# A change to a kernel

A Trainium2 kernel in Tile for eight cores. Each change is traced through the code before it is run; then its result is given, and at the end why.

## The inputs

From the reference program:

~~~python
D_MODEL = 1024
BATCH = 1
SEQ = 256
DEPTH = 4
N_MIXERS = 3
FOX_HEADS = 16
FOX_HEAD_DIM = D_MODEL // FOX_HEADS
Q_BLOCK = 128
S5_GROUP = 16
S5_GROUPS = D_MODEL // S5_GROUP
S5_STATE = 64
SCAN_CHUNK = 128
POOL_WINDOWS = (2, 4, 8, 16)
POOL_GROUP = D_MODEL // len(POOL_WINDOWS)
D_FF = ((8 * D_MODEL + 3 * 256 - 1) // (3 * 256)) * 256
DN_ALPHA = (2.0 * DEPTH) ** 0.25
DN_BETA = (8.0 * DEPTH) ** -0.25
LN_EPS = 1e-5
N_FOX = (DEPTH + 2) // 3
N_S5 = (DEPTH + 1) // 3
N_POOL = DEPTH // 3
kernel_name = "fox_s5_pool_interleaved_deepnorm"
_drawn_inputs = setup_float32
def setup_float32(seed: int = 0) -> dict:
    key = jax.random.key(0)
    ks = jax.random.split(key, 32)
    f32 = jnp.float32
    def nrm(k, shape, sc):
        return jax.random.normal(k, shape, f32) * sc
    d = D_MODEL
    a_im_base = math.pi * jnp.arange(S5_STATE, dtype=f32)
    return {
        "x": nrm(ks[0], (BATCH, SEQ, d), 1.0),
        "ln_g": 1.0 + nrm(ks[1], (DEPTH, 2, d), 0.02),
        "ln_b": nrm(ks[2], (DEPTH, 2, d), 0.02),
        "fox_w_qkv": nrm(ks[3], (N_FOX, d, 3 * d), d ** -0.5),
        "fox_w_f": nrm(ks[4], (N_FOX, d, FOX_HEADS), 0.1 * d ** -0.5),
        "fox_b_f": jax.random.uniform(ks[5], (N_FOX, FOX_HEADS), f32, 1.0, 6.0),
        "fox_w_o": nrm(ks[6], (N_FOX, d, d), DN_BETA * d ** -0.5),
        "s5_w_in": nrm(ks[7], (N_S5, d, d), d ** -0.5),
        "s5_a_re": -0.5 + nrm(ks[8], (N_S5, S5_GROUPS, S5_STATE), 0.01),
        "s5_a_im": a_im_base + nrm(ks[9], (N_S5, S5_GROUPS, S5_STATE), 0.01),
        "s5_log_dt": jax.random.uniform(ks[10], (N_S5, S5_GROUPS), f32, math.log(1e-3), math.log(1e-1)),
        "s5_b_re": nrm(ks[11], (N_S5, S5_GROUPS, S5_STATE, S5_GROUP), (2 * S5_GROUP) ** -0.5),
        "s5_b_im": nrm(ks[12], (N_S5, S5_GROUPS, S5_STATE, S5_GROUP), (2 * S5_GROUP) ** -0.5),
        "s5_c_re": nrm(ks[13], (N_S5, S5_GROUPS, S5_GROUP, S5_STATE), S5_STATE ** -0.5),
        "s5_c_im": nrm(ks[14], (N_S5, S5_GROUPS, S5_GROUP, S5_STATE), S5_STATE ** -0.5),
        "s5_d": nrm(ks[15], (N_S5, d), 1.0),
        "s5_w_glu": nrm(ks[16], (N_S5, d, 2 * d), DN_BETA * d ** -0.5),
        "s5_b_glu": nrm(ks[17], (N_S5, 2 * d), 0.02),
        "pool_w_in": nrm(ks[18], (N_POOL, d, d), d ** -0.5),
        "pool_w_grp": nrm(ks[19], (N_POOL, len(POOL_WINDOWS), POOL_GROUP, POOL_GROUP), POOL_GROUP ** -0.5),
        "pool_scale": 1.0 + nrm(ks[20], (N_POOL, d), 0.02),
        "pool_w_out": nrm(ks[21], (N_POOL, d, d), DN_BETA * d ** -0.5),
        "ffn_w1": nrm(ks[22], (DEPTH, d, D_FF), d ** -0.5),
        "ffn_w3": nrm(ks[23], (DEPTH, d, D_FF), d ** -0.5),
        "ffn_w2": nrm(ks[24], (DEPTH, D_FF, d), DN_BETA * D_FF ** -0.5),
    }
def setup_float32(seed=0):
    import zlib
    import numpy as np
    out = dict(_drawn_inputs(seed))
    spreads = {}
    factors = {'fox_w_f': 37.087,
     's5_a_re': 64.0,
     's5_a_im': 64.0,
     's5_log_dt': 64.0,
     's5_b_re': 64.0,
     's5_b_im': 64.0,
     's5_c_re': 64.0,
     's5_c_im': 64.0,
     's5_b_glu': 28.294,
     'pool_scale': 76.324}
    for name, (base, spread) in spreads.items():
        noise = np.random.default_rng([zlib.crc32(name.encode()), seed]).standard_normal(out[name].shape)
        drawn = base * np.exp(spread * noise) if base else spread * noise
        out[name] = __import__('jax').numpy.asarray(drawn.astype(out[name].dtype))
    for name, factor in factors.items():
        out[name] = (out[name] * factor).astype(out[name].dtype)
    return out
def setup_inputs():
    return {k: jnp.asarray(v).astype(jnp.bfloat16) for k, v in setup_float32(0).items()}
~~~

## The kernel

This version passes the check below. Parts that the changes do not touch are left out, as marked.

~~~python
import math
import numpy as np
from concourse import bass, mybir
BF = mybir.dt.bfloat16
F32 = mybir.dt.float32
AF = mybir.ActivationFunctionType
ALU = mybir.AluOpType
AX = mybir.AxisListType
ALPHA = 8.0 ** 0.25
EPS = 1e-5
NEG = -1e30
def input_shard_spec():
    a = ("core_a", "core_b", "hbm")
    return {
        "ln_g": (None, None, a),
        "ln_b": (None, None, a),
        "fox_w_f": (None, None, a),
        "fox_b_f": (None, a),
        "fox_w_o": (None, None, a),
        "s5_w_in": (None, None, a),
        "s5_a_re": (None, a, None),
        "s5_a_im": (None, a, None),
# ... lines 23 to 33 left out
    }
def _band_tables():
    t = np.arange(256)
    out = np.zeros((4, 256, 256), np.float32)
    for g in range(4):
        w = 2 << g
        s = t[:, None]
        tt = t[None, :]
        inside = (s <= tt) & (s > tt - w)
        out[g] = inside / np.minimum(tt + 1, w) - (s == tt)
    return out
def kernel(tc, ins, outs):
    nc = tc.nc
    G = [list(range(8))]
    x = ins["x"]
    MT = [(0, 128), (128, 128), (256, 96)]
# ... lines 50 to 57 left out
    band_dram = nc.inline_tensor(_band_tables().astype(bf))
# ... lines 59 to 61 left out
    mg_dram = nc.inline_tensor(m2.reshape(128, 128))
    kk_dram = nc.inline_tensor(np.broadcast_to(np.arange(65, dtype=np.float32), (128, 65)).copy())
    pid = nc.partition_id()
    with tc.sbuf_pool(name="w", bufs=1) as wp, tc.sbuf_pool(name="t", bufs=2) as tp, tc.psum_pool(name="ps", bufs=1) as pp:
        cnt = [0]
        def psum(tag, bufs, shape=(128, 512), dt=F32):
            cnt[0] += 1
            return pp.tile(list(shape), dt, name=f"ps{tag}{cnt[0]}", tag=tag, bufs=bufs)
        def pA():
            return psum("A", 3)
        def pB():
            return psum("B", 2)
        def pC():
            return psum("C", 2)
        def pT():
            return psum("D", 1, (128, 1024), BF)
        def tmp(shape, dt, tag, bufs=2):
            cnt[0] += 1
            return tp.tile(list(shape), dt, name=f"{tag}{cnt[0]}", tag=tag, bufs=bufs)
        def wt(shape, dt, name):
            return wp.tile(list(shape), dt, name=name)
        cst = wt([128, 512], BF, "cst")
        nc.sync.dma_start(out=cst[:], in_=cdram[:, :])
        ident, ntri, nones, maskneg = (cst[:, 128 * i : 128 * i + 128] for i in range(4))
        xs = tmp([128, 2, 1024], BF, "big", 1)
        nc.sync.dma_start(out=xs[:], in_=x[0].rearrange("(h p) d -> p h d", p=128))
        wq, wf, bfr, wo = [], [], [], []
        for i in range(2):
            wq.append(wt([128, 8, 3, 128], BF, f"wq{i}"))
            wf.append(wt([128, 8, 2], BF, f"wf{i}"))
            bfr.append(wt([128, 2], BF, f"bfr{i}"))
            wo.append(wt([128, 8, 128], BF, f"wo{i}"))
        def load_fox(i):
            for q in range(3):
                nc.sync.dma_start(
                    out=wq[i][:, :, q, :],
                    in_=ins["fox_w_qkv"][i].rearrange("(p j) c -> p j c", j=8)[:, :, bass.ds(pid * 128 + q * 1024, 128)],
                )
            nc.sync.dma_start(out=wf[i][:], in_=ins["fox_w_f"][i].rearrange("(p j) c -> p j c", j=8))
            nc.sync.dma_start(out=bfr[i][:], in_=ins["fox_b_f"][i : i + 1].partition_broadcast(128) if False else ins["fox_b_f"][i : i + 1, :].broadcast_to([128, 2]))
            nc.sync.dma_start(out=wo[i][:], in_=ins["fox_w_o"][i].rearrange("(p j) c -> p j c", j=8))
        w1 = [wt([128, 8, 352], BF, f"w1_{i}") for i in range(4)]
        w3 = [wt([128, 8, 352], BF, f"w3_{i}") for i in range(4)]
        w2 = [wt([128, 3, 1024], BF, f"w2_{i}") for i in range(4)]
        def load_ffn(i):
            nc.sync.dma_start(out=w1[i][:], in_=ins["ffn_w1"][i].rearrange("(p j) c -> p j c", j=8))
            nc.sync.dma_start(out=w3[i][:], in_=ins["ffn_w3"][i].rearrange("(p j) c -> p j c", j=8))
            nc.sync.dma_start(out=w2[i][:, 0:2, :], in_=ins["ffn_w2"][i][0:256, :].rearrange("(k p) c -> p k c", p=128))
            nc.sync.dma_start(out=w2[i][0:96, 2, :], in_=ins["ffn_w2"][i][256:352, :])
        load_fox(0)
        xo = wt([128, 2, 128], BF, "xo")
        nc.sync.dma_start(out=xo[:], in_=x[0].rearrange("(h p) d -> p h d", p=128)[:, :, bass.ds(pid * 128, 128)])
        gbrow = wt([128, 2, 8, 128], BF, "gbrow")
        nc.sync.dma_start(out=gbrow[:, 0, :, :], in_=ins["ln_g"][:, :, :].rearrange("l s d -> (l s) d").rearrange("(o a) d -> o a d", o=1).broadcast_to([128, 8, 128]))
        nc.sync.dma_start(out=gbrow[:, 1, :, :], in_=ins["ln_b"][:, :, :].rearrange("l s d -> (l s) d").rearrange("(o a) d -> o a d", o=1).broadcast_to([128, 8, 128]))
        gb16 = wt([16, 128], BF, "gb16")
        nc.sync.dma_start(out=gb16[0:8, :], in_=ins["ln_g"][:, :, :].rearrange("l s d -> (l s) d"))
        nc.sync.dma_start(out=gb16[8:16, :], in_=ins["ln_b"][:, :, :].rearrange("l s d -> (l s) d"))
        load_ffn(0)
        win5 = wt([128, 8, 128], BF, "win5")
        nc.sync.dma_start(out=win5[:], in_=ins["s5_w_in"][0].rearrange("(p j) c -> p j c", j=8))
        par = {}
        for nm in ("s5_a_re", "s5_a_im"):
            par[nm] = wt([128, 4], BF, nm)
            nc.sync.dma_start(out=par[nm][:], in_=ins[nm][0].rearrange("(gp g2) p -> (g2 p) gp", g2=2))
        par["dt"] = wt([128, 4], BF, "logdt")
        for g2 in range(2):
            nc.sync.dma_start(
                out=par["dt"][64 * g2 : 64 * g2 + 64, :],
                in_=ins["s5_log_dt"][0:1, :].rearrange("o (gp g2) -> o g2 gp", g2=2)[:, g2, :].broadcast_to([64, 4]),
            )
        for nm in ("s5_b_re", "s5_b_im"):
            par[nm] = wt([128, 4, 16], BF, nm)
            nc.sync.dma_start(out=par[nm][:], in_=ins[nm][0].rearrange("(gp g2) p c -> (g2 p) gp c", g2=2))
        for nm in ("s5_c_re", "s5_c_im"):
            par[nm] = wt([128, 2, 64], BF, nm)
            for g2 in range(2):
                nc.sync.dma_start(out=par[nm][:, g2, :], in_=ins[nm][0].rearrange("g c p -> (g c) p"))
        dsk = wt([128, 1], BF, "dsk")
        nc.sync.dma_start(out=dsk[:], in_=ins["s5_d"][0:1, :].rearrange("o d -> d o"))
        mgm = wt([128, 128], F32, "mgm")
        nc.sync.dma_start(out=mgm[:], in_=mg_dram[:, :])
        kk = wt([128, 65], F32, "kk")
        nc.sync.dma_start(out=kk[:], in_=kk_dram[:, :])
        wglu = wt([128, 8, 2, 128], BF, "wglu")
        bglu = wt([128, 2, 128], BF, "bglu")
        for q in range(2):
            nc.sync.dma_start(
                out=wglu[:, :, q, :],
                in_=ins["s5_w_glu"][0].rearrange("(p j) c -> p j c", j=8)[:, :, bass.ds(pid * 128 + q * 1024, 128)],
            )
            nc.sync.dma_start(out=bglu[:, q, :], in_=ins["s5_b_glu"][0:1, bass.ds(pid * 128 + q * 1024, 128)].broadcast_to([128, 128]))
        load_ffn(1)
        winp = wt([128, 8, 128], BF, "winp")
        nc.sync.dma_start(out=winp[:], in_=ins["pool_w_in"][0].rearrange("(p j) c -> p j c", j=8))
        band = wt([128, 2, 256], BF, "band")
        nc.sync.dma_start(out=band[:], in_=band_dram[bass.ds(pid // 2, 1), :, :].rearrange("o (k p) t -> p (o k) t", p=128))
        wgrp = tmp([128, 4, 2, 256], BF, "big", 1)
        nc.sync.dma_start(out=wgrp[:], in_=ins["pool_w_grp"][0].rearrange("g (k p) d -> p g k d", p=128))
        wout = wt([128, 8, 128], BF, "wout")
        nc.sync.dma_start(out=wout[:], in_=ins["pool_w_out"][0].rearrange("(k p) c -> p k c", p=128))
        psc = wt([128, 8], BF, "psc")
        nc.sync.dma_start(out=psc[:], in_=ins["pool_scale"][0].rearrange("(k p) -> p k", p=128))
        load_ffn(2)
        load_fox(1)
        load_ffn(3)
        ah = [None, None]
        x0 = [wt([128, 8, 128], BF, f"x0_{h}") for h in range(2)]
        for h in range(2):
            tt = pT()
            for k in range(8):
                nc.tensor.transpose(tt[:, k * 128 : k * 128 + 128], xs[:, h, k::8], ident)
# ... lines 174 to 177 left out
        negh = wt([128, 1], F32, "negh")
        nc.vector.memset(negh[:], -0.5)
        gbcol = wt([128, 16], F32, "gbcol")
        t_ = pT()
        nc.tensor.transpose(t_[:, 0:16], gb16[:, :], ident[0:16, 0:16])
        nc.vector.tensor_copy(gbcol[:], t_[:, 0:16])
        def pack(name, n):
            return [[wt([128, 8, 128], BF, f"{name}{i}_{h}") for h in range(2)] for i in range(n)]
        hT = pack("hT", 4) * 2
        ex = pack("ex", 2) * 2
        rc = pack("rc", 2) * 2
        sr = [[wt([128, 8, 2], F32, f"sr{i}_{h}") for h in range(2)] for i in range(8)]
# ... lines 190 to 193 left out
        PJ = "R (a j) f -> S (R a) j f"
        NAT = "R p f -> S p R f"
        def gather(dst, src, pat):
            sem = cc.sems[nsem[0]]
            nsem[0] += 1
            kw = {"sizes": {"j": 8}} if "j" in pat else {}
            inc = cc.remote_dma_broadcast_einops(dst[:], src[:], remote_sem=sem, repeat=pat, **kw)
            cc.wait_inc(sem, inc, acquire=[dst[:]])
        def alltoall(dst, src):
            sem = cc.sems[nsem[0]]
            nsem[0] += 1
            inc = cc.remote_dma_broadcast_einops(dst[:], src[:], remote_sem=sem, rearrange="R p S f -> S p R f")
            cc.wait_inc(sem, inc, acquire=[dst[:]])
        def ln(st, h, zps):
            zsb = tmp([128, 128], F32, "zsb", 3)
            sq = tmp([128, 128], F32, "sq", 1)
            s2 = tmp([128, 2], F32, "s2", 3)
            nc.vector.scalar_tensor_tensor(out=zsb[:], in0=zps, scalar=1.0, in1=ah[h][:], op0=ALU.mult, op1=ALU.add, accum_out=s2[:, 0:1])
            nc.scalar.activation(out=sq[:], in_=zsb[:], func=AF.Square, accum_out=s2[:, 1:2])
            gather(sr[st][h], s2, NAT)
            sm = tmp([128, 2], F32, "sm", 3)
            mu = tmp([128, 4], F32, "mu", 3)
            nc.vector.tensor_reduce(out=sm[:], in_=sr[st][h][:].rearrange("p r k -> p k r"), axis=AX.X, op=ALU.add)
            nc.vector.tensor_scalar(out=mu[:, 0:1], in0=sm[:, 0:1], scalar1=1.0 / 1024, scalar2=None, op0=ALU.mult)
            nc.vector.scalar_tensor_tensor(out=mu[:, 1:2], in0=mu[:, 0:1], scalar=1.0, in1=mu[:, 0:1], op0=ALU.mult, op1=ALU.mult)
            nc.vector.scalar_tensor_tensor(out=mu[:, 2:3], in0=sm[:, 1:2], scalar=1.0 / 1024, in1=mu[:, 1:2], op0=ALU.mult, op1=ALU.subtract)
            nc.vector.tensor_scalar(out=mu[:, 2:3], in0=mu[:, 2:3], scalar1=EPS, scalar2=None, op0=ALU.add)
            nc.gpsimd.tensor_tensor(out=mu[:, 3:4], in0=mu[:, 2:3], in1=negh[:], op=ALU.pow)
            zh = tmp([128, 128], BF, "zh", 3)
            nc.vector.tensor_scalar(out=zh[:], in0=zsb[:], scalar1=mu[:, 0:1], scalar2=mu[:, 3:4], op0=ALU.subtract, op1=ALU.mult)
            t1 = tmp([128, 128], F32, "t1", 2)
            if st == 7:
                nc.vector.tensor_tensor(out=t1[:], in0=zh[:], in1=gbrow[:, 0, st, :], op=ALU.mult)
                ho = tmp([128, 128], BF, "ho", 2)
                nc.vector.tensor_tensor(out=ho[:], in0=t1[:], in1=gbrow[:, 1, st, :], op=ALU.add)
                gather(hT[st][h], ho, NAT)
                nc.sync.dma_start(out=outs[0][0][h * 128 : h * 128 + 128, :], in_=hT[st][h][:].rearrange("p r f -> p (r f)"))
                return
            tt = pT()
            nc.tensor.transpose(tt[:, 0:128], zh[:], ident)
            hs = tmp([128, 128], BF, "hs", 3)
            nc.scalar.activation(out=hs[:], in_=tt[:, 0:128], func=AF.Identity, scale=gbcol[:, st : st + 1], bias=gbcol[:, 8 + st : 9 + st])
            gather(hT[st][h], hs, PJ)
            nc.vector.tensor_tensor(out=t1[:], in0=zh[:], in1=gbrow[:, 0, st, :], op=ALU.mult)
            nc.vector.tensor_tensor(out=t1[:], in0=t1[:], in1=gbrow[:, 1, st, :], op=ALU.add)
            a_ = tmp([128, 128], F32, f"ah{h}", 2)
            nc.vector.tensor_scalar(out=a_[:], in0=t1[:], scalar1=ALPHA, scalar2=None, op0=ALU.mult)
            ah[h] = a_
        def ffn(i, h):
            hin = hT[2 * i][h]
            hid = tmp([128, 3, 128], BF, "hid", 2)
            for m, (m0, mn) in enumerate(MT):
                ps = pA()
                for k in range(8):
                    nc.tensor.matmul(ps[0:mn, 0:128], lhsT=w1[i][:, k, m0 : m0 + mn], rhs=hin[:, k, :], start=k == 0, stop=k == 7)
                for k in range(8):
                    nc.tensor.matmul(ps[0:mn, 128:256], lhsT=w3[i][:, k, m0 : m0 + mn], rhs=hin[:, k, :], start=k == 0, stop=k == 7)
                s = tmp([128, 128], F32, "silu", 3)
                nc.scalar.activation(out=s[0:mn, :], in_=ps[0:mn, 0:128], func=AF.Silu)
                nc.vector.tensor_tensor(out=hid[0:mn, m, :], in0=s[0:mn, :], in1=ps[0:mn, 128:256], op=ALU.mult)
            y = tmp([128, 8, 128], BF, "y", 2)
            for n in range(2):
                ps = pB()
                for k, (m0, mn) in enumerate(MT):
                    nc.tensor.matmul(ps[:], lhsT=hid[0:mn, k, :], rhs=w2[i][0:mn, k, n * 512 : n * 512 + 512], start=k == 0, stop=k == 2)
                dst = y[:, n * 4 : n * 4 + 4, :].rearrange("p s f -> p (s f)")
                if n == 0:
                    nc.scalar.copy(out=dst, in_=ps[:])
                else:
                    nc.vector.tensor_copy(dst, ps[:])
            alltoall(rc[i][h], y)
            zp = pC()
            for r in range(8):
                nc.tensor.matmul(zp[:, 0:128], lhsT=ident, rhs=rc[i][h][:, r, :], start=r == 0, stop=r == 7)
            ln(2 * i + 1, h, zp[:, 0:128])
        fk, fv, fl = {}, {}, {}
        def fox(i, layer, h, hin):
# ... lines 271 to 310 left out
            for e in range(2):
                S = pA()
# ... lines 313 to 320 left out
                P = tmp([128, 256], BF, "P", 3)
# ... lines 322 to 327 left out
                PT = tmp([128, 256], BF, "PT", 3)
# ... lines 329 to 335 left out
            for e in range(2):
                for b in range(h + 1):
                    nc.tensor.matmul(po[:, 0:128], lhsT=fv[i][b][:, e, :], rhs=pe[e][:, b * 128 : b * 128 + 128], start=n == 0, stop=n == tot - 1)
                    n += 1
            o = tmp([128, 128], BF, "osb", 2)
            nc.vector.tensor_copy(o[:], po[:, 0:128])
            gather(ex[layer][h], o, PJ)
            zp = pC()
            for k in range(8):
                nc.tensor.matmul(zp[:, 0:128], lhsT=ex[layer][h][:, k, :], rhs=wo[i][:, k, :], start=k == 0, stop=k == 7)
            ln(2 * layer, h, zp[:, 0:128])
        TWO_PI = 2 * math.pi
        MAGIC = 12582912.0
        def s5_params():
            V = nc.vector
            P4 = lambda n: wt([128, 4], F32, n)
            are, aim, dt = P4("are"), P4("aim"), P4("dtt")
            V.tensor_copy(are[:], par["s5_a_re"][:])
# ... lines 354 to 358 left out
            nc.scalar.activation(out=mag[:], in_=ard[:], func=AF.Exp)
            def reduce_angle(dst, src, shift, scratch):
                V.tensor_scalar(out=dst, in0=src, scalar1=shift, scalar2=None, op0=ALU.add)
                V.tensor_scalar(out=scratch, in0=dst, scalar1=1.0 / TWO_PI, scalar2=MAGIC, op0=ALU.mult, op1=ALU.add)
                V.tensor_scalar(out=scratch, in0=scratch, scalar1=-MAGIC, scalar2=None, op0=ALU.add)
                V.scalar_tensor_tensor(out=dst, in0=scratch, scalar=-6.28125, in1=dst, op0=ALU.mult, op1=ALU.add)
                V.scalar_tensor_tensor(out=dst, in0=scratch, scalar=-(TWO_PI - 6.28125), in1=dst, op0=ALU.mult, op1=ALU.add)
                V.tensor_scalar(out=dst, in0=dst, scalar1=3.141592, scalar2=-3.141592, op0=ALU.min, op1=ALU.max)
# ... lines 367 to 409 left out
            bb = lambda t: t[:].rearrange("p (g o) -> p g o", o=1).broadcast_to([128, 4, 16])
            def cmul(outr, outi, sr_, si_, xr, xi, u1):
                V.tensor_tensor(out=outr, in0=xr, in1=bb(sr_), op=ALU.mult)
                V.tensor_tensor(out=u1, in0=xi, in1=bb(si_), op=ALU.mult)
                V.tensor_tensor(out=outr, in0=outr, in1=u1, op=ALU.subtract)
                V.tensor_tensor(out=outi, in0=xi, in1=bb(sr_), op=ALU.mult)
                V.tensor_tensor(out=u1, in0=xr, in1=bb(si_), op=ALU.mult)
                V.tensor_tensor(out=outi, in0=outi, in1=u1, op=ALU.add)
            BL = wt([128, 4, 2, 4, 16], F32, "BL")
# ... lines 419 to 423 left out
            BD = wt([128, 4, 2, 128], BF, "BD")
# ... lines 425 to 432 left out
            BT = wt([128, 4, 2, 128], BF, "BT")
# ... lines 434 to 438 left out
            CR = wt([128, 2, 128], F32, "CR")
# ... lines 440 to 444 left out
            KA = wt([128, 5, 2, 128], BF, "KA")
# ... lines 446 to 463 left out
            KL = wt([128, 4, 128], BF, "KL")
# ... lines 465 to 474 left out
            df = wt([128, 1], F32, "df")
            V.tensor_copy(df[:], dsk[:])
            V.scalar_tensor_tensor(out=KL[:, 0, :], in0=ident, scalar=df[:], in1=KL[:, 0, :], op0=ALU.mult, op1=ALU.add)
            up = wt([128, 4, 4, 64], BF, "s5up")
            nc.gpsimd.memset(up[:], 0.0)
            return dict(ang=ang, scr=scr, up=up, M4=M4, sinT=sinT, cosT=cosT, BT=BT, KA=KA, KL=KL)
        def s5():
            V = nc.vector
            layer = 1
            u = wt([128, 4, 64], BF, "s5u")
            up = s5p["up"]
            for h in range(2):
                ps = pA()
                for k in range(8):
                    nc.tensor.matmul(ps[:, 0:128], lhsT=win5[:, k, :], rhs=hT[1][h][:, k, :], start=k == 0, stop=k == 7)
                V.tensor_copy(u[:, :, 32 * h : 32 * h + 32], ps[:, 0:128].rearrange("p (n s) -> p s n", s=4))
                for gp in range(4):
                    sl = slice(32 * gp, 32 * gp + 32)
                    dst, src = up[sl, :, gp, 32 * h : 32 * h + 32], ps[sl, 0:128].rearrange("p (n s) -> p s n", s=4)
                    if gp % 2:
                        V.tensor_copy(dst, src)
                    else:
                        nc.scalar.copy(out=dst, in_=src)
            X = [pA(), pA()]
            for r in range(2):
                for s in range(4):
                    nc.tensor.matmul(X[r][:, 0:256], lhsT=s5p["BT"][:, 3 - s, r, :], rhs=up[:, s, :, :].rearrange("p g n -> p (g n)"), start=s == 0, stop=s == 3)
            cosT, sinT = s5p["cosT"], s5p["sinT"]
            c1, s1 = cosT[:, :, 1:65], sinT[:, :, 1:65]
            c0, s0 = cosT[:, :, 0:64], sinT[:, :, 0:64]
# ... lines 505 to 523 left out
            E = [wt([128, 4, 64], BF, f"E{r}") for r in range(2)]
# ... lines 525 to 530 left out
            Y = pA()
            for t in range(4):
                for s in range(t + 1):
                    nc.tensor.matmul(Y[:, t * 64 : t * 64 + 64], lhsT=s5p["KL"][:, t - s, :], rhs=u[:, s, :], start=s == 0, stop=False, skip_group_check=True)
                for gp in range(4):
                    sl = slice(32 * gp, 32 * gp + 32)
                    for r in range(2):
                        nc.tensor.matmul(Y[sl, t * 64 : t * 64 + 64], lhsT=s5p["KA"][:, t + 1, r, sl], rhs=E[r][:, gp, :], start=False, stop=r == 1, tile_position=(0, 32 * gp), skip_group_check=True)
            for h in range(2):
                ge = tmp([128, 128], BF, "ge", 2)
                nc.scalar.activation(
                    out=ge[:].rearrange("p (n s) -> p s n", s=4),
                    in_=Y[:, 0:256].rearrange("p (s n) -> p s n", s=4)[:, :, 32 * h : 32 * h + 32],
                    func=AF.Gelu_apprx_tanh,
                )
                gather(ex[layer][h], ge, PJ)
                pg = pB()
                for k in range(8):
                    nc.tensor.matmul(pg[:, 0:256], lhsT=ex[layer][h][:, k, :], rhs=wglu[:, k, :, :].rearrange("p a b -> p (a b)"), start=k == 0, stop=k == 7)
                vg = tmp([128, 256], F32, "vg", 2)
                V.tensor_tensor(out=vg[:], in0=pg[:, 0:256], in1=bglu[:].rearrange("p a b -> p (a b)"), op=ALU.add)
                sg = tmp([128, 128], F32, "sg", 2)
                nc.scalar.activation(out=sg[:], in_=vg[:, 128:256], func=AF.Tanh, scale=0.5)
                V.scalar_tensor_tensor(out=sg[:], in0=sg[:], scalar=1.0, in1=vg[:, 0:128], op0=ALU.add, op1=ALU.mult)
                V.tensor_scalar(out=sg[:], in0=sg[:], scalar1=0.5, scalar2=None, op0=ALU.mult)
                ln(2 * layer, h, sg[:])
        def pool_params():
            V = nc.vector
            pscf = wt([128, 8], F32, "pscf")
            V.tensor_copy(pscf[:], psc[:])
            wos = wt([128, 8, 128], BF, "wos")
            for k in range(8):
                V.tensor_scalar(out=wos[:, k, :], in0=wout[:, k, :], scalar1=pscf[:, k : k + 1], scalar2=None, op0=ALU.mult)
            weff = wt([128, 8, 128], BF, "weff")
            for g in range(4):
                wT = tmp([128, 2, 2, 128], BF, "wgT", 2)
                tt = pT()
                for kc in range(2):
                    for kd in range(2):
                        nc.tensor.transpose(tt[:, (kd * 2 + kc) * 128 : (kd * 2 + kc) * 128 + 128], wgrp[:, g, kc, kd * 128 : kd * 128 + 128], ident)
                nc.scalar.copy(out=wT[:].rearrange("p a b c -> p (a b c)"), in_=tt[:, 0:512])
                pw = pC()
                for kc in range(2):
                    for kd in range(2):
                        nc.tensor.matmul(pw[:, kc * 128 : kc * 128 + 128], lhsT=wT[:, kd, kc, :], rhs=wos[:, g * 2 + kd, :], start=kd == 0, stop=kd == 1)
                V.tensor_copy(weff[:, 2 * g : 2 * g + 2, :].rearrange("p a b -> p (a b)"), pw[:, 0:256])
            return weff
        pu = [wt([128, 128], BF, f"pu{h}") for h in range(2)]
        def pool(h):
            layer = 2
            ps = pA()
            for k in range(8):
                nc.tensor.matmul(ps[:, 0:128], lhsT=hT[3][h][:, k, :], rhs=winp[:, k, :], start=k == 0, stop=k == 7)
            nc.vector.tensor_copy(pu[h][:], ps[:, 0:128])
            pm = pA()
            for b in range(h + 1):
                nc.tensor.matmul(pm[:, 0:128], lhsT=pu[b][:], rhs=band[:, b, h * 128 : h * 128 + 128], start=b == 0, stop=b == h)
            m = tmp([128, 128], BF, "pm", 2)
            nc.scalar.copy(out=m[:], in_=pm[:, 0:128])
            gather(ex[layer][h], m, NAT)
            zp = pC()
            for k in range(8):
                nc.tensor.matmul(zp[:, 0:128], lhsT=ex[layer][h][:, k, :], rhs=weff[:, k, :], start=k == 0, stop=k == 7)
            ln(2 * layer, h, zp[:, 0:128])
        for h in range(2):
            fox(0, 0, h, x0[h])
        s5p = s5_params()
        for h in range(2):
            ffn(0, h)
        s5()
        weff = pool_params()
        for h in range(2):
            ffn(1, h)
        for h in range(2):
            pool(h)
        for h in range(2):
            ffn(2, h)
        for h in range(2):
            fox(1, 3, h, hT[5][h])
        for h in range(2):
            ffn(3, h)
        cc_cm.__exit__(None, None, None)
~~~

## The check

Each version is built for the chip and then run in the instruction-level simulator with its race detector on. The run must end, and the outputs must be finite and agree with the reference within bounds. A version can fail by a data race, a semaphore race, a deadlock, NaN or inf, wrong values, a read of memory that it has not written, or a refusal by the build. The simulator fills memory that was never written with NaN and refuses most reads of bytes that still belong to an earlier tile. Tile gives a tile its slot at its first write; tiles of one tag take their slots in the order in which the code first writes them, while other ready work may be reordered; a deadlock over slots is found when the kernel is built. The race detector takes semaphore waits and drains, with what follows from them, as order. Queue order serves between TensorE's matmuls and transposes, except in the row-tile case below; on another engine it does not order a compute instruction's write after an earlier compute instruction's read, whatever the distance. It also counts as data races, when nothing orders them, two engines on one PSUM bank and 32-partition quadrant, reads included; two matmuls from different row tiles of one tiling mode into one bank and quadrant; and two Pool instructions in which different Q7 cores both read or both write the same 16 partitions, the cores being counted from each operand's start partition. A wait on an engine's compute instruction covers its earlier compute instructions. Most reads of SBUF or PSUM bytes last written under another tensor's name are refused, padding included.

## Change 1, to the kernel above

~~~diff
--- before.py
+++ after.py
@@ -91,80 +91,95 @@
             wf.append(wt([128, 8, 2], BF, f"wf{i}"))
             bfr.append(wt([128, 2], BF, f"bfr{i}"))
             wo.append(wt([128, 8, 128], BF, f"wo{i}"))
-        def load_fox(i):
+        loads = []
+        def now(out, in_):
+            return nc.sync.dma_start(out=out, in_=in_)
+        def later(out, in_):
+            loads.append(lambda: nc.sync.dma_start(out=out, in_=in_))
+        def load_fox(i, D):
             for q in range(3):
-                nc.sync.dma_start(
-                    out=wq[i][:, :, q, :],
-                    in_=ins["fox_w_qkv"][i].rearrange("(p j) c -> p j c", j=8)[:, :, bass.ds(pid * 128 + q * 1024, 128)],
+                D(
+                    wq[i][:, :, q, :],
+                    ins["fox_w_qkv"][i].rearrange("(p j) c -> p j c", j=8)[:, :, bass.ds(pid * 128 + q * 1024, 128)],
                 )
-            nc.sync.dma_start(out=wf[i][:], in_=ins["fox_w_f"][i].rearrange("(p j) c -> p j c", j=8))
-            nc.sync.dma_start(out=bfr[i][:], in_=ins["fox_b_f"][i : i + 1].partition_broadcast(128) if False else ins["fox_b_f"][i : i + 1, :].broadcast_to([128, 2]))
-            nc.sync.dma_start(out=wo[i][:], in_=ins["fox_w_o"][i].rearrange("(p j) c -> p j c", j=8))
+            D(wf[i][:], ins["fox_w_f"][i].rearrange("(p j) c -> p j c", j=8))
+            D(bfr[i][:], ins["fox_b_f"][i : i + 1, :].broadcast_to([128, 2]))
+            D(wo[i][:], ins["fox_w_o"][i].rearrange("(p j) c -> p j c", j=8))
         w1 = [wt([128, 8, 352], BF, f"w1_{i}") for i in range(4)]
         w3 = [wt([128, 8, 352], BF, f"w3_{i}") for i in range(4)]
         w2 = [wt([128, 3, 1024], BF, f"w2_{i}") for i in range(4)]
-        def load_ffn(i):
-            nc.sync.dma_start(out=w1[i][:], in_=ins["ffn_w1"][i].rearrange("(p j) c -> p j c", j=8))
-            nc.sync.dma_start(out=w3[i][:], in_=ins["ffn_w3"][i].rearrange("(p j) c -> p j c", j=8))
-            nc.sync.dma_start(out=w2[i][:, 0:2, :], in_=ins["ffn_w2"][i][0:256, :].rearrange("(k p) c -> p k c", p=128))
-            nc.sync.dma_start(out=w2[i][0:96, 2, :], in_=ins["ffn_w2"][i][256:352, :])
-        load_fox(0)
+        def load_up(i, D):
+            for w, nm in ((w1, "ffn_w1"), (w3, "ffn_w3")):
+                v = ins[nm][i].rearrange("(p j) c -> p j c", j=8)
+                for q in range(2):
+                    D(w[i][:, 4 * q : 4 * q + 4, :], v[:, 4 * q : 4 * q + 4, :])
+        def load_dn(i, D):
+            for k in range(2):
+                D(w2[i][:, k, :], ins["ffn_w2"][i][128 * k : 128 * k + 128, :])
+            D(w2[i][0:96, 2, :], ins["ffn_w2"][i][256:352, :])
+        load_fox(0, now)
         xo = wt([128, 2, 128], BF, "xo")
-        nc.sync.dma_start(out=xo[:], in_=x[0].rearrange("(h p) d -> p h d", p=128)[:, :, bass.ds(pid * 128, 128)])
+        now(xo[:], x[0].rearrange("(h p) d -> p h d", p=128)[:, :, bass.ds(pid * 128, 128)])
         gbrow = wt([128, 2, 8, 128], BF, "gbrow")
-        nc.sync.dma_start(out=gbrow[:, 0, :, :], in_=ins["ln_g"][:, :, :].rearrange("l s d -> (l s) d").rearrange("(o a) d -> o a d", o=1).broadcast_to([128, 8, 128]))
-        nc.sync.dma_start(out=gbrow[:, 1, :, :], in_=ins["ln_b"][:, :, :].rearrange("l s d -> (l s) d").rearrange("(o a) d -> o a d", o=1).broadcast_to([128, 8, 128]))
         gb16 = wt([16, 128], BF, "gb16")
-        nc.sync.dma_start(out=gb16[0:8, :], in_=ins["ln_g"][:, :, :].rearrange("l s d -> (l s) d"))
-        nc.sync.dma_start(out=gb16[8:16, :], in_=ins["ln_b"][:, :, :].rearrange("l s d -> (l s) d"))
-        load_ffn(0)
-        win5 = wt([128, 8, 128], BF, "win5")
-        nc.sync.dma_start(out=win5[:], in_=ins["s5_w_in"][0].rearrange("(p j) c -> p j c", j=8))
+        for q, nm in enumerate(("ln_g", "ln_b")):
+            v = ins[nm][:, :, :].rearrange("l s d -> (l s) d")
+            now(gb16[8 * q : 8 * q + 8, :], v)
+        load_up(0, now)
+        for q, nm in enumerate(("ln_g", "ln_b")):
+            v = ins[nm][:, :, :].rearrange("l s d -> (l s) d")
+            now(gbrow[:, q, :, :], v.rearrange("(o a) d -> o a d", o=1).broadcast_to([128, 8, 128]))
+        load_dn(0, now)
         par = {}
         for nm in ("s5_a_re", "s5_a_im"):
             par[nm] = wt([128, 4], BF, nm)
-            nc.sync.dma_start(out=par[nm][:], in_=ins[nm][0].rearrange("(gp g2) p -> (g2 p) gp", g2=2))
+            now(par[nm][:], ins[nm][0].rearrange("(gp g2) p -> (g2 p) gp", g2=2))
         par["dt"] = wt([128, 4], BF, "logdt")
         for g2 in range(2):
-            nc.sync.dma_start(
-                out=par["dt"][64 * g2 : 64 * g2 + 64, :],
-                in_=ins["s5_log_dt"][0:1, :].rearrange("o (gp g2) -> o g2 gp", g2=2)[:, g2, :].broadcast_to([64, 4]),
+            now(
+                par["dt"][64 * g2 : 64 * g2 + 64, :],
+                ins["s5_log_dt"][0:1, :].rearrange("o (gp g2) -> o g2 gp", g2=2)[:, g2, :].broadcast_to([64, 4]),
             )
         for nm in ("s5_b_re", "s5_b_im"):
             par[nm] = wt([128, 4, 16], BF, nm)
-            nc.sync.dma_start(out=par[nm][:], in_=ins[nm][0].rearrange("(gp g2) p c -> (g2 p) gp c", g2=2))
+            now(par[nm][:], ins[nm][0].rearrange("(gp g2) p c -> (g2 p) gp c", g2=2))
         for nm in ("s5_c_re", "s5_c_im"):
             par[nm] = wt([128, 2, 64], BF, nm)
             for g2 in range(2):
-                nc.sync.dma_start(out=par[nm][:, g2, :], in_=ins[nm][0].rearrange("g c p -> (g c) p"))
+                now(par[nm][:, g2, :], ins[nm][0].rearrange("g c p -> (g c) p"))
         dsk = wt([128, 1], BF, "dsk")
-        nc.sync.dma_start(out=dsk[:], in_=ins["s5_d"][0:1, :].rearrange("o d -> d o"))
+        now(dsk[:], ins["s5_d"][0:1, :].rearrange("o d -> d o"))
         mgm = wt([128, 128], F32, "mgm")
-        nc.sync.dma_start(out=mgm[:], in_=mg_dram[:, :])
+        now(mgm[:], mg_dram[:, :])
         kk = wt([128, 65], F32, "kk")
-        nc.sync.dma_start(out=kk[:], in_=kk_dram[:, :])
+        now(kk[:], kk_dram[:, :])
+        win5 = wt([128, 8, 128], BF, "win5")
+        later(win5[:], ins["s5_w_in"][0].rearrange("(p j) c -> p j c", j=8))
         wglu = wt([128, 8, 2, 128], BF, "wglu")
         bglu = wt([128, 2, 128], BF, "bglu")
         for q in range(2):
-            nc.sync.dma_start(
-                out=wglu[:, :, q, :],
-                in_=ins["s5_w_glu"][0].rearrange("(p j) c -> p j c", j=8)[:, :, bass.ds(pid * 128 + q * 1024, 128)],
+            later(
+                wglu[:, :, q, :],
+                ins["s5_w_glu"][0].rearrange("(p j) c -> p j c", j=8)[:, :, bass.ds(pid * 128 + q * 1024, 128)],
             )
-            nc.sync.dma_start(out=bglu[:, q, :], in_=ins["s5_b_glu"][0:1, bass.ds(pid * 128 + q * 1024, 128)].broadcast_to([128, 128]))
-        load_ffn(1)
+            later(bglu[:, q, :], ins["s5_b_glu"][0:1, bass.ds(pid * 128 + q * 1024, 128)].broadcast_to([128, 128]))
+        load_up(1, later)
+        load_dn(1, later)
+        wgrp = tmp([128, 4, 2, 256], BF, "big", 1)
+        later(wgrp[:], ins["pool_w_grp"][0].rearrange("g (k p) d -> p g k d", p=128))
+        wout = wt([128, 8, 128], BF, "wout")
+        later(wout[:], ins["pool_w_out"][0].rearrange("(k p) c -> p k c", p=128))
+        psc = wt([128, 8], BF, "psc")
+        later(psc[:], ins["pool_scale"][0].rearrange("(k p) -> p k", p=128))
         winp = wt([128, 8, 128], BF, "winp")
-        nc.sync.dma_start(out=winp[:], in_=ins["pool_w_in"][0].rearrange("(p j) c -> p j c", j=8))
+        later(winp[:], ins["pool_w_in"][0].rearrange("(p j) c -> p j c", j=8))
         band = wt([128, 2, 256], BF, "band")
-        nc.sync.dma_start(out=band[:], in_=band_dram[bass.ds(pid // 2, 1), :, :].rearrange("o (k p) t -> p (o k) t", p=128))
-        wgrp = tmp([128, 4, 2, 256], BF, "big", 1)
-        nc.sync.dma_start(out=wgrp[:], in_=ins["pool_w_grp"][0].rearrange("g (k p) d -> p g k d", p=128))
-        wout = wt([128, 8, 128], BF, "wout")
-        nc.sync.dma_start(out=wout[:], in_=ins["pool_w_out"][0].rearrange("(k p) c -> p k c", p=128))
-        psc = wt([128, 8], BF, "psc")
-        nc.sync.dma_start(out=psc[:], in_=ins["pool_scale"][0].rearrange("(k p) -> p k", p=128))
-        load_ffn(2)
-        load_fox(1)
-        load_ffn(3)
+        later(band[:], band_dram[bass.ds(pid // 2, 1), :, :].rearrange("o (k p) t -> p (o k) t", p=128))
+        load_up(2, later)
+        load_dn(2, later)
+        load_fox(1, later)
+        load_up(3, later)
+        load_dn(3, later)
         ah = [None, None]
         x0 = [wt([128, 8, 128], BF, f"x0_{h}") for h in range(2)]
         for h in range(2):
@@ -193,52 +208,67 @@
         nsem = [0]
         PJ = "R (a j) f -> S (R a) j f"
         NAT = "R p f -> S p R f"
-        def gather(dst, src, pat):
+        def pump(gate, n=1):
+            for _ in range(n):
+                if loads:
+                    d = loads.pop(0)()
+                    tc.add_manual_dep(d.ins, gate.ins.name, mybir.DependencyInfo(mybir.DependencyClass.Sync, mybir.DependencyReason.DATA), reason="load after send")
+        extra = []
+        def gather(dst, src, pat, gate=None):
             sem = cc.sems[nsem[0]]
             nsem[0] += 1
             kw = {"sizes": {"j": 8}} if "j" in pat else {}
             inc = cc.remote_dma_broadcast_einops(dst[:], src[:], remote_sem=sem, repeat=pat, **kw)
             cc.wait_inc(sem, inc, acquire=[dst[:]])
-        def alltoall(dst, src):
+            if gate is not None:
+                pump(gate)
+        def alltoall(dst, src, gate):
             sem = cc.sems[nsem[0]]
             nsem[0] += 1
             inc = cc.remote_dma_broadcast_einops(dst[:], src[:], remote_sem=sem, rearrange="R p S f -> S p R f")
             cc.wait_inc(sem, inc, acquire=[dst[:]])
+            pump(gate)
         def ln(st, h, zps):
-            zsb = tmp([128, 128], F32, "zsb", 3)
-            sq = tmp([128, 128], F32, "sq", 1)
-            s2 = tmp([128, 2], F32, "s2", 3)
-            nc.vector.scalar_tensor_tensor(out=zsb[:], in0=zps, scalar=1.0, in1=ah[h][:], op0=ALU.mult, op1=ALU.add, accum_out=s2[:, 0:1])
-            nc.scalar.activation(out=sq[:], in_=zsb[:], func=AF.Square, accum_out=s2[:, 1:2])
-            gather(sr[st][h], s2, NAT)
-            sm = tmp([128, 2], F32, "sm", 3)
-            mu = tmp([128, 4], F32, "mu", 3)
-            nc.vector.tensor_reduce(out=sm[:], in_=sr[st][h][:].rearrange("p r k -> p k r"), axis=AX.X, op=ALU.add)
-            nc.vector.tensor_scalar(out=mu[:, 0:1], in0=sm[:, 0:1], scalar1=1.0 / 1024, scalar2=None, op0=ALU.mult)
-            nc.vector.scalar_tensor_tensor(out=mu[:, 1:2], in0=mu[:, 0:1], scalar=1.0, in1=mu[:, 0:1], op0=ALU.mult, op1=ALU.mult)
-            nc.vector.scalar_tensor_tensor(out=mu[:, 2:3], in0=sm[:, 1:2], scalar=1.0 / 1024, in1=mu[:, 1:2], op0=ALU.mult, op1=ALU.subtract)
-            nc.vector.tensor_scalar(out=mu[:, 2:3], in0=mu[:, 2:3], scalar1=EPS, scalar2=None, op0=ALU.add)
-            nc.gpsimd.tensor_tensor(out=mu[:, 3:4], in0=mu[:, 2:3], in1=negh[:], op=ALU.pow)
-            zh = tmp([128, 128], BF, "zh", 3)
-            nc.vector.tensor_scalar(out=zh[:], in0=zsb[:], scalar1=mu[:, 0:1], scalar2=mu[:, 3:4], op0=ALU.subtract, op1=ALU.mult)
+            with tc.high_priority():
+                zsb = tmp([128, 128], F32, "zsb", 3)
+                sq = tmp([128, 128], F32, "sq", 1)
+                s2 = tmp([128, 2], F32, "s2", 3)
+                nc.vector.scalar_tensor_tensor(out=zsb[:], in0=zps, scalar=1.0, in1=ah[h][:], op0=ALU.mult, op1=ALU.add, accum_out=s2[:, 0:1])
+                gate = nc.scalar.activation(out=sq[:], in_=zsb[:], func=AF.Square, scale=1.0 / 32, accum_out=s2[:, 1:2])
+            gather(sr[st][h], s2, NAT, gate)
+            yield
+            with tc.high_priority():
+                sm = tmp([128, 2], F32, "sm", 3)
+                mu = tmp([128, 4], F32, "mu", 3)
+                nc.vector.tensor_reduce(out=sm[:], in_=sr[st][h][:].rearrange("p r k -> p k r"), axis=AX.X, op=ALU.add)
+                nc.vector.scalar_tensor_tensor(out=mu[:, 1:2], in0=sm[:, 0:1], scalar=2.0**-20, in1=sm[:, 0:1], op0=ALU.mult, op1=ALU.mult)
+                nc.vector.scalar_tensor_tensor(out=mu[:, 2:3], in0=sm[:, 1:2], scalar=EPS, in1=mu[:, 1:2], op0=ALU.add, op1=ALU.subtract)
+                nc.gpsimd.tensor_tensor(out=mu[:, 3:4], in0=mu[:, 2:3], in1=negh[:], op=ALU.pow)
+                nc.vector.tensor_scalar(out=mu[:, 0:1], in0=sm[:, 0:1], scalar1=1.0 / 1024, scalar2=None, op0=ALU.mult)
+                zh = tmp([128, 128], BF, "zh", 3)
+                nc.vector.tensor_scalar(out=zh[:], in0=zsb[:], scalar1=mu[:, 0:1], scalar2=mu[:, 3:4], op0=ALU.subtract, op1=ALU.mult)
+                if st < 7:
+                    tt = pT()
+                    nc.tensor.transpose(tt[:, 0:128], zh[:], ident)
+                    hs = tmp([128, 128], BF, "hs", 3)
+                    gate = nc.scalar.activation(out=hs[:], in_=tt[:, 0:128], func=AF.Identity, scale=gbcol[:, st : st + 1], bias=gbcol[:, 8 + st : 9 + st])
             t1 = tmp([128, 128], F32, "t1", 2)
             if st == 7:
-                nc.vector.tensor_tensor(out=t1[:], in0=zh[:], in1=gbrow[:, 0, st, :], op=ALU.mult)
-                ho = tmp([128, 128], BF, "ho", 2)
-                nc.vector.tensor_tensor(out=ho[:], in0=t1[:], in1=gbrow[:, 1, st, :], op=ALU.add)
+                with tc.high_priority():
+                    nc.vector.tensor_tensor(out=t1[:], in0=zh[:], in1=gbrow[:, 0, st, :], op=ALU.mult)
+                    ho = tmp([128, 128], BF, "ho", 2)
+                    nc.vector.tensor_tensor(out=ho[:], in0=t1[:], in1=gbrow[:, 1, st, :], op=ALU.add)
                 gather(hT[st][h], ho, NAT)
                 nc.sync.dma_start(out=outs[0][0][h * 128 : h * 128 + 128, :], in_=hT[st][h][:].rearrange("p r f -> p (r f)"))
+                yield
                 return
-            tt = pT()
-            nc.tensor.transpose(tt[:, 0:128], zh[:], ident)
-            hs = tmp([128, 128], BF, "hs", 3)
-            nc.scalar.activation(out=hs[:], in_=tt[:, 0:128], func=AF.Identity, scale=gbcol[:, st : st + 1], bias=gbcol[:, 8 + st : 9 + st])
-            gather(hT[st][h], hs, PJ)
+            gather(hT[st][h], hs, PJ, gate)
             nc.vector.tensor_tensor(out=t1[:], in0=zh[:], in1=gbrow[:, 0, st, :], op=ALU.mult)
             nc.vector.tensor_tensor(out=t1[:], in0=t1[:], in1=gbrow[:, 1, st, :], op=ALU.add)
             a_ = tmp([128, 128], F32, f"ah{h}", 2)
             nc.vector.tensor_scalar(out=a_[:], in0=t1[:], scalar1=ALPHA, scalar2=None, op0=ALU.mult)
             ah[h] = a_
+            yield
         def ffn(i, h):
             hin = hT[2 * i][h]
             hid = tmp([128, 3, 128], BF, "hid", 2)
@@ -260,12 +290,13 @@
                 if n == 0:
                     nc.scalar.copy(out=dst, in_=ps[:])
                 else:
-                    nc.vector.tensor_copy(dst, ps[:])
-            alltoall(rc[i][h], y)
+                    gate = nc.vector.tensor_copy(dst, ps[:])
+            alltoall(rc[i][h], y, gate)
+            yield
             zp = pC()
             for r in range(8):
                 nc.tensor.matmul(zp[:, 0:128], lhsT=ident, rhs=rc[i][h][:, r, :], start=r == 0, stop=r == 7)
-            ln(2 * i + 1, h, zp[:, 0:128])
+            yield from ln(2 * i + 1, h, zp[:, 0:128])
         fk, fv, fl = {}, {}, {}
         def fox(i, layer, h, hin):
             q0 = h * 128
@@ -338,12 +369,13 @@
                     nc.tensor.matmul(po[:, 0:128], lhsT=fv[i][b][:, e, :], rhs=pe[e][:, b * 128 : b * 128 + 128], start=n == 0, stop=n == tot - 1)
                     n += 1
             o = tmp([128, 128], BF, "osb", 2)
-            nc.vector.tensor_copy(o[:], po[:, 0:128])
-            gather(ex[layer][h], o, PJ)
+            gate = nc.vector.tensor_copy(o[:], po[:, 0:128])
+            gather(ex[layer][h], o, PJ, gate)
+            yield
             zp = pC()
             for k in range(8):
                 nc.tensor.matmul(zp[:, 0:128], lhsT=ex[layer][h][:, k, :], rhs=wo[i][:, k, :], start=k == 0, stop=k == 7)
-            ln(2 * layer, h, zp[:, 0:128])
+            yield from ln(2 * layer, h, zp[:, 0:128])
         TWO_PI = 2 * math.pi
         MAGIC = 12582912.0
         def s5_params():
@@ -478,23 +510,27 @@
             up = wt([128, 4, 4, 64], BF, "s5up")
             nc.gpsimd.memset(up[:], 0.0)
             return dict(ang=ang, scr=scr, up=up, M4=M4, sinT=sinT, cosT=cosT, BT=BT, KA=KA, KL=KL)
-        def s5():
+        s5u = {}
+        def s5_in(h):
+            V = nc.vector
+            if h == 0:
+                s5u["u"] = wt([128, 4, 64], BF, "s5u")
+            u, up = s5u["u"], s5p["up"]
+            ps = pA()
+            for k in range(8):
+                nc.tensor.matmul(ps[:, 0:128], lhsT=win5[:, k, :], rhs=hT[1][h][:, k, :], start=k == 0, stop=k == 7)
+            V.tensor_copy(u[:, :, 32 * h : 32 * h + 32], ps[:, 0:128].rearrange("p (n s) -> p s n", s=4))
+            for gp in range(4):
+                sl = slice(32 * gp, 32 * gp + 32)
+                dst, src = up[sl, :, gp, 32 * h : 32 * h + 32], ps[sl, 0:128].rearrange("p (n s) -> p s n", s=4)
+                if gp % 2:
+                    V.tensor_copy(dst, src)
+                else:
+                    nc.scalar.copy(out=dst, in_=src)
+        def s5_core():
             V = nc.vector
             layer = 1
-            u = wt([128, 4, 64], BF, "s5u")
-            up = s5p["up"]
-            for h in range(2):
-                ps = pA()
-                for k in range(8):
-                    nc.tensor.matmul(ps[:, 0:128], lhsT=win5[:, k, :], rhs=hT[1][h][:, k, :], start=k == 0, stop=k == 7)
-                V.tensor_copy(u[:, :, 32 * h : 32 * h + 32], ps[:, 0:128].rearrange("p (n s) -> p s n", s=4))
-                for gp in range(4):
-                    sl = slice(32 * gp, 32 * gp + 32)
-                    dst, src = up[sl, :, gp, 32 * h : 32 * h + 32], ps[sl, 0:128].rearrange("p (n s) -> p s n", s=4)
-                    if gp % 2:
-                        V.tensor_copy(dst, src)
-                    else:
-                        nc.scalar.copy(out=dst, in_=src)
+            u, up = s5u["u"], s5p["up"]
             X = [pA(), pA()]
             for r in range(2):
                 for s in range(4):
@@ -538,22 +574,29 @@
                         nc.tensor.matmul(Y[sl, t * 64 : t * 64 + 64], lhsT=s5p["KA"][:, t + 1, r, sl], rhs=E[r][:, gp, :], start=False, stop=r == 1, tile_position=(0, 32 * gp), skip_group_check=True)
             for h in range(2):
                 ge = tmp([128, 128], BF, "ge", 2)
-                nc.scalar.activation(
+                gate = nc.scalar.activation(
                     out=ge[:].rearrange("p (n s) -> p s n", s=4),
                     in_=Y[:, 0:256].rearrange("p (s n) -> p s n", s=4)[:, :, 32 * h : 32 * h + 32],
                     func=AF.Gelu_apprx_tanh,
                 )
-                gather(ex[layer][h], ge, PJ)
-                pg = pB()
-                for k in range(8):
-                    nc.tensor.matmul(pg[:, 0:256], lhsT=ex[layer][h][:, k, :], rhs=wglu[:, k, :, :].rearrange("p a b -> p (a b)"), start=k == 0, stop=k == 7)
-                vg = tmp([128, 256], F32, "vg", 2)
-                V.tensor_tensor(out=vg[:], in0=pg[:, 0:256], in1=bglu[:].rearrange("p a b -> p (a b)"), op=ALU.add)
-                sg = tmp([128, 128], F32, "sg", 2)
-                nc.scalar.activation(out=sg[:], in_=vg[:, 128:256], func=AF.Tanh, scale=0.5)
-                V.scalar_tensor_tensor(out=sg[:], in0=sg[:], scalar=1.0, in1=vg[:, 0:128], op0=ALU.add, op1=ALU.mult)
-                V.tensor_scalar(out=sg[:], in0=sg[:], scalar1=0.5, scalar2=None, op0=ALU.mult)
-                ln(2 * layer, h, sg[:])
+                gather(ex[layer][h], ge, PJ, gate)
+        def s5(h):
+            V = nc.vector
+            layer = 1
+            s5_in(h)
+            if h == 1:
+                s5_core()
+            yield
+            pg = pB()
+            for k in range(8):
+                nc.tensor.matmul(pg[:, 0:256], lhsT=ex[layer][h][:, k, :], rhs=wglu[:, k, :, :].rearrange("p a b -> p (a b)"), start=k == 0, stop=k == 7)
+            vg = tmp([128, 256], F32, "vg", 2)
+            V.tensor_tensor(out=vg[:], in0=pg[:, 0:256], in1=bglu[:].rearrange("p a b -> p (a b)"), op=ALU.add)
+            sg = tmp([128, 128], F32, "sg", 2)
+            nc.scalar.activation(out=sg[:], in_=vg[:, 128:256], func=AF.Tanh, scale=0.5)
+            V.scalar_tensor_tensor(out=sg[:], in0=sg[:], scalar=1.0, in1=vg[:, 0:128], op0=ALU.add, op1=ALU.mult)
+            V.tensor_scalar(out=sg[:], in0=sg[:], scalar1=0.5, scalar2=None, op0=ALU.mult)
+            yield from ln(2 * layer, h, sg[:])
         def pool_params():
             V = nc.vector
             pscf = wt([128, 8], F32, "pscf")
@@ -586,27 +629,42 @@
             for b in range(h + 1):
                 nc.tensor.matmul(pm[:, 0:128], lhsT=pu[b][:], rhs=band[:, b, h * 128 : h * 128 + 128], start=b == 0, stop=b == h)
             m = tmp([128, 128], BF, "pm", 2)
-            nc.scalar.copy(out=m[:], in_=pm[:, 0:128])
-            gather(ex[layer][h], m, NAT)
+            gate = nc.scalar.copy(out=m[:], in_=pm[:, 0:128])
+            gather(ex[layer][h], m, NAT, gate)
+            yield
             zp = pC()
             for k in range(8):
                 nc.tensor.matmul(zp[:, 0:128], lhsT=ex[layer][h][:, k, :], rhs=weff[:, k, :], start=k == 0, stop=k == 7)
-            ln(2 * layer, h, zp[:, 0:128])
-        for h in range(2):
-            fox(0, 0, h, x0[h])
-        s5p = s5_params()
-        for h in range(2):
-            ffn(0, h)
-        s5()
-        weff = pool_params()
-        for h in range(2):
-            ffn(1, h)
-        for h in range(2):
-            pool(h)
-        for h in range(2):
-            ffn(2, h)
-        for h in range(2):
-            fox(1, 3, h, hT[5][h])
-        for h in range(2):
-            ffn(3, h)
+            yield from ln(2 * layer, h, zp[:, 0:128])
+        s5box = {}
+        def chain(h):
+            yield from fox(0, 0, h, x0[h])
+            yield from ffn(0, h)
+            yield from s5(h)
+            yield from ffn(1, h)
+            yield from pool(h)
+            yield from ffn(2, h)
+            yield from fox(1, 3, h, hT[5][h])
+            yield from ffn(3, h)
+        order = ["A"] * 3 + ["B"] * 2
+        for i in range(4):
+            order += list("ABAABABBBAAB" if i == 0 else "ABAABABABABB" if i < 3 else "ABAAB")
+        chains = {"A": chain(0), "B": chain(1)}
+        left = {"A": 24, "B": 24}
+        with tc.manual_schedule(engines={mybir.EngineType.Pool}):
+            done = 0
+            for c in order + ["A", "B"] * 24:
+                if left[c] == 0:
+                    continue
+                next(chains[c])
+                left[c] -= 1
+                done += 1
+                if done == 5:
+                    s5p = s5_params()
+                if done == 20:
+                    weff = pool_params()
+            for c in chains.values():
+                assert next(c, None) is None
+        while loads:
+            loads.pop(0)()
         cc_cm.__exit__(None, None, None)
~~~

### Trace

1. Hunks in order.
(a) `now`/`later`/`loads`: some weight DMAs are issued at once, others queued. `load_ffn` becomes `load_up` (4 DMAs) plus `load_dn` (3). The destinations are the same `wt` tiles, and `wgrp` is still in tag "big".
(b) `pump`, `gather(..., gate)` and `alltoall(..., gate)`: each gated call pops one load and adds a manual dependency.
(c) `ln` becomes a generator with two yields, `high_priority` blocks and new variance arithmetic.
(d) `ffn`, `fox` and `pool` yield after their sends.
(e) `s5` is split into `s5_in`, `s5_core` and `s5`.
(f) The driver interleaves `chain(0)` and `chain(1)` by `order`, with Pool under `manual_schedule`.

2. Do the split loads cover the same bytes? `w[i][:, 4 * q : 4 * q + 4, :]` for q=0,1 covers j=0..7 from the matching slice of `v`. `w2[i][:, k, :]` takes rows 128k to 128k+127, which is what `(k p) c -> p k c` gave, and the 96-row tail is unchanged. `later` makes its lambda from function arguments, so each entry binds its own `out` and `in_`, and no loop variable leaks. The coverage is identical.

3. Queue contents, numbered: win5 1; wglu0 2, bglu0 3, wglu1 4, bglu1 5; up(1) 6-9; dn(1) 10-12; wgrp 13; wout 14; psc 15; winp 16; band 17; up(2) 18-21; dn(2) 22-24; fox(1): wq 25-27, wf 28, bfr 29, wo 30; up(3) 31-34; dn(3) 35-37.

4. Steps per chain: every stage has one yield of its own and two from `ln`, so 8 × 3 = 24, which matches `left`. Every step pumps once except three kinds: step 7 of A (`s5_in` only) pumps none, step 7 of B pumps two (the two `ge` gathers), and step 24 (`gather(hT[st][h], ho, NAT)`) has no gate. After the 24th yield, `return` follows, so `next(c, None)` returns None.

5. Question: is any weight read by code traced before its load? First trips: A1 pumps 1, A2 2, A3 3, B1 4, B2 5; done=5 traces `s5_params`, whose inputs were all loaded by `now`.
Then "ABAABABBBAAB": A4 pumps 6, B3 7, A5 8, A6 9, B4 10. A7 runs `s5_in(0)`, which reads `win5` (load 1), `hT[1][0]` (gathered in A6) and `s5p` (set at done=5). B5 pumps 11, B6 12, B7 13 and 14, A8 15, A9 16, B8 17. A8 reads `wglu`/`bglu` (2-5).

6. Middle trips, "ABAABABABABB": A10 reads `w1[1]`, `w3[1]`, `w2[1]` (6-12, complete at B6), then pumps 18. B9 19, A11 20. Here done=20 traces `pool_params`, reading `wgrp`, `wout` and `psc` (13-15, complete). A12 21, B10 22; A13 reads `winp` and `band` (16, 17) and pumps 23; B11 24; A14 reads `weff` and pumps 25; B12 26, A15 27, B13 28, B14 29.

7. Last trips: A16 needs 18-24, complete at B11; it pumps 30. B15 31, A17 32, A18 33, B16 34. A19 is `fox(1,3,0)`, needing 25-29, complete at B14; it pumps 35. B17 36; A20 reads `wo[1]` (30) and pumps 37; B18, A21, B19 and B20 find the queue empty or nothing left to load. The fourth string gives A22 (needs 31-37, complete), B21, A23, A24, B22, and the tail gives B23 and B24. That is 48 steps, so no read precedes its load in code order.

8. Do the chains cross safely? A8 reads `ex[1][0]`, which is gathered inside `s5_core`, traced at B7, done=14; A8 is done=15. `s5_core` reads both halves of `s5u["u"]`, and A7 comes before B7. B13 reads `pu[0]`, written at A13. B19 needs keys of half 0, from A19. The key tiles' lines are left out, but A1 comes before B1 and A19 before B19, as in the old order. These crossings hold.

9. `cc.sems` indices: 24 gathers or alltoalls per half, 48 in all, as before: `s5_core` holds the two that the `s5` loop held. Each call takes a fresh `nsem` value, and the order is a Python constant equal on every core, so indices agree. The increments of two calls never meet at one wait.

10. Cross-core reuse: `hT = pack("hT", 4) * 2` makes `hT[4][h]` the bytes of `hT[0][h]`. Could a remote core's send land while a slow core still reads in `ffn(0, h)`? A core sends `hT[4][h]` only after waiting for `sr[4][h]` from all eight. Each core's `s2` send depends on its own zsb, back through pool, ffn 1, s5, and `rc[0][h]`, whose contents come from the matmuls that read `hT[0][h]`. The dependency passes through `s5_core`, which `chain(1)` runs for both halves, and B7 stands before A8 (step 8), so this interleaving of the halves does not cut it. The same chain covers `ex[0]`/`ex[2]`, `ex[1]`/`ex[3]` (the readers in step 8 feed sg, then s2), `rc[0]`/`rc[2]`, and `hT[1]`/`hT[5]` through u and Y.

11. Slots: could interleaving hold more tiles than a tag has? Across a yield live `zsb` (one per half, 2 of 3 buffers) and `ah{h}` (its own tag per half, the old one read at the next `ln` before its successor but one). PSUM tags open and close within one step: `zp` is consumed by the zsb instruction before the yield, `pT` by `hs`. X and Y, three of tag A, lie inside `s5_core` as before. `ge` takes two of two within that function. `wgrp` in "big" waits for `xs`, whose printed transposes are traced before B7.

12. Deadlock through Pool order or gates? Under `manual_schedule` Pool keeps code order. Every wait follows its own send, each pow follows the wait for its statistics, and the up memset comes at done=5. Each pumped DMA follows its gate in code, and its reader follows later still. All edges, slots included, point forward in code order, and every core has the same code. No cycle can form from the printed lines.

13. Gate names: in `ffn`, n=1 always assigns `gate`; in `ln`, the Square or the Identity activation assigns it. The st=7 gather passes none. `add_manual_dep(d.ins, gate.ins.name, ...)` has the documented argument shape, with class Sync, which makes a real wait; an edge only adds order and removes none.

14. Arithmetic: `scale=1.0 / 32` makes Square give z²/1024, since the Trainium skill states that an activation computes func(scale·in + bias). So sm[1] is the mean square. `2.0**-20 * sm0 * sm0` is (sum/1024)². Then `(sm1 + EPS) - mu1` is variance plus eps. mu[0] is written before zh reads it. The operands are SBUF columns of equal start partition, so the two-input quadrant rule is met, and the pow on Pool touches SBUF only.

15. Last, the generators: `high_priority` blocks contain no yield, so contexts nest properly. `s5p` and `weff` are closure variables assigned before A7 and A14. fox, input_shard_spec and s5_params are partly left out, and nothing is rested on those lines.

16. Weighing: no fault was found. The riskiest new access is the `pool_params` read of `wgrp`, `wout` and `psc` at done=20, closed by the pumps at B7 and A8 (done 14 and 15); next is A8's read of `ex[1][0]`, closed by B7 standing one place earlier. What remains is the builder's handling of `manual_schedule` and Sync edges. The forecast is a pass.

Verdict before the run: it passes the check (chance of passing: 82 in 100).

### Result

The version passed the check.

## Why change 1 passed

A near version read memory that it had not written, or went out of bounds:

~~~text
concourse.bass_interp.WorkerFailure: Worker process crashed during simulation: 1 (exit code 1), 2 (exit code 1), 3 (exit code 1), 4 (exit code 1), 5 (exit code 1), 6 (exit code 1), 7 (exit code 1), 8 (exit code 1)
Worker 1 raised RuntimeError: Attempt to read data for sbuf tensor ex1_0_232 (id: 65) accessed memory that's uninitialized
(The other workers' errors are in this exception's `raised`, and on stderr.)
~~~

From that version to this one:

~~~diff
--- before.py
+++ after.py
@@ -649,5 +649,5 @@
         order = ["A"] * 3 + ["B"] * 2
         for i in range(4):
-            order += list("ABAABABABABB") if i < 3 else list("ABAAB")
+            order += list("ABAABABBBAAB" if i == 0 else "ABAABABABABB" if i < 3 else "ABAAB")
         chains = {"A": chain(0), "B": chain(1)}
         left = {"A": 24, "B": 24}
~~~

The easiest place to break was half 0's read of `ex[1][0]`. Splitting `s5` put the sends of both halves into `s5_core`, which only `chain(1)` runs (`if h == 1:`), while `chain(0)` reads the result after its own `yield`, in its eighth step. Here Tile makes a read wait for a write only if the write is traced earlier, and `cc.wait_inc` executes nothing itself: of this core's reads and writes of the buffer in `acquire=`, it holds only the later ones. So B's seventh step must be traced before A's eighth.

The string `"ABAABABBBAAB"` does that. After the first five steps come A4 B3 A5 A6 B4 A7 B5 B6 B7 A8: `s5_core` is step 14 and the read of `ex[1][0]` step 15. The near version used `"ABAABABABABB"` in the first round too: A4 B3 A5 A6 B4 A7 B5 A8 B6 A9 B7. A8 was step 13 and B7 step 16, so the matmul over `ex[layer][h]` had no earlier send into that tile and no arrival to wait for. Its message names that tile, `ex1_0_232`, as uninitialized; likely the reader is the `wglu` matmul. The one differing line is this `order` string. In the kernel before the change, each `gather(ex[layer][h], ge, PJ)` stood just before its read in one loop trip.

On a chip. No chip run of this version is shown, and a pass in the simulator leaves that open.

The trace in hindsight. The forecast was right. Step 8 decided it: A8 reads `ex[1][0]`, sent at B7 (step 14), and A8 is step 15; the near version's failure with A8 at 13 and B7 at 16 confirms that this was the live risk. Step 16 ranked the `pool_params` reads first, which also hold: loads 13 and 14 leave at B7, 15 at A8, the reads come at step 20. The result settles the doubt left in step 16 about `manual_schedule` and the Sync edges, and step 12's finding that no cycle forms. Step 11 could not see the tiles inside the left-out lines of `fox`.

To carry over. When a kernel is split into interleaved generators and one chain produces data for the other, walk the order string by hand and check that each producing step is traced before its reader, since `acquire=` holds later reads and writes of the buffer, not earlier ones.
